# A change to a kernel

A Trainium2 kernel in Tile. Each change is traced through the code before it is run; then its result is given, and at the end why.

## The inputs

From the reference program:

~~~python
D_MODEL = 1024
BATCH = 1
SEQ = 1024
DEPTH = 2
N_HEADS_A = 8
HEAD_DIM_A = 64
KV_LATENT = 256
IDX_HEADS = 8
IDX_DIM = 64
TOPK_MAX = 256
Q_BLOCK = 128
SSM_D_INNER = 1024
SSM_HEADS = 16
SSM_HEAD_DIM = SSM_D_INNER // SSM_HEADS
SSM_GROUPS = 2
SSM_STATE = 128
SSM_CONV = 4
SSM_CHUNK = 128
SC_WIDTH = D_MODEL
SC_CONV = 3
D_FF = -(-8 * D_MODEL // (3 * 256)) * 256
EPS = 1e-6
A_SIZES = (N_HEADS_A * HEAD_DIM_A, KV_LATENT, IDX_HEADS * IDX_DIM, IDX_DIM, IDX_HEADS)
B_SIZES = (SSM_D_INNER, SSM_D_INNER + 2 * SSM_GROUPS * SSM_STATE, SSM_HEADS)
D_IN_EVEN = sum(A_SIZES) + sum(B_SIZES)
D_OUT_EVEN = N_HEADS_A * HEAD_DIM_A + SSM_D_INNER
kernel_name = "hybrid_dsa_ssd_shortconv_trunk"
_drawn_inputs = setup_inputs
def setup_inputs(seed: int = 0) -> dict:
    key = jax.random.key(seed)
    ks = jax.random.split(key, 32)
    def nrm(k, shape, fan_in):
        return jax.random.normal(k, shape, jnp.float32) * (fan_in ** -0.5)
    def gain(k, n):
        return 1.0 + 0.02 * jax.random.normal(k, (n,), jnp.float32)
    dt0 = jnp.exp(jax.random.uniform(ks[10], (SSM_HEADS,), jnp.float32, np.log(1e-3), np.log(1e-1)))
    return {
        "x": jax.random.normal(ks[0], (BATCH, SEQ, D_MODEL), jnp.float32),
        "l0_attn_norm": gain(ks[1], D_MODEL),
        "l0_in_w": nrm(ks[2], (D_MODEL, D_IN_EVEN), D_MODEL),
        "l0_kv_norm": gain(ks[3], KV_LATENT),
        "l0_w_uk": nrm(ks[4], (N_HEADS_A, HEAD_DIM_A, KV_LATENT), KV_LATENT),
        "l0_w_uv": nrm(ks[5], (N_HEADS_A, KV_LATENT, HEAD_DIM_A), KV_LATENT),
        "l0_conv_w": nrm(ks[6], (SSM_CONV, SSM_D_INNER + 2 * SSM_GROUPS * SSM_STATE), SSM_CONV),
        "l0_conv_b": 0.02 * jax.random.normal(ks[7], (SSM_D_INNER + 2 * SSM_GROUPS * SSM_STATE,), jnp.float32),
        "l0_dt_bias": dt0 + jnp.log(-jnp.expm1(-dt0)),
        "l0_A_log": jnp.log(jax.random.uniform(ks[8], (SSM_HEADS,), jnp.float32, 1.0, 16.0)),
        "l0_D": 1.0 + 0.1 * jax.random.normal(ks[9], (SSM_HEADS,), jnp.float32),
        "l0_ssm_norm": gain(ks[11], SSM_D_INNER),
        "l0_out_w": nrm(ks[12], (D_OUT_EVEN, D_MODEL), D_OUT_EVEN),
        "l0_ffn_norm": gain(ks[13], D_MODEL),
        "l0_w_gate": nrm(ks[14], (D_MODEL, D_FF), D_MODEL),
        "l0_w_up": nrm(ks[15], (D_MODEL, D_FF), D_MODEL),
        "l0_w_down": nrm(ks[16], (D_FF, D_MODEL), D_FF),
        "l1_conv_norm": gain(ks[17], D_MODEL),
        "l1_in_w": nrm(ks[18], (D_MODEL, 3 * SC_WIDTH), D_MODEL),
        "l1_conv_w": nrm(ks[19], (SC_CONV, SC_WIDTH), SC_CONV),
        "l1_out_w": nrm(ks[20], (SC_WIDTH, D_MODEL), SC_WIDTH),
        "l1_ffn_norm": gain(ks[21], D_MODEL),
        "l1_w_gate": nrm(ks[22], (D_MODEL, D_FF), D_MODEL),
        "l1_w_up": nrm(ks[23], (D_MODEL, D_FF), D_MODEL),
        "l1_w_down": nrm(ks[24], (D_FF, D_MODEL), D_FF),
        "final_norm": gain(ks[25], D_MODEL),
    }
def setup_inputs(seed=0):
    import zlib
    import numpy as np
    out = dict(_drawn_inputs(seed))
    spreads = {}
    factors = {'l0_kv_norm': 8.0,
     'l0_ssm_norm': 2.979,
     'l0_ffn_norm': 3.36,
     'l1_conv_norm': 2.775,
     'l1_ffn_norm': 5.833,
     'final_norm': 2.805}
    for name, (base, spread) in spreads.items():
        noise = np.random.default_rng([zlib.crc32(name.encode()), seed]).standard_normal(out[name].shape)
        drawn = base * np.exp(spread * noise) if base else spread * noise
        out[name] = __import__('jax').numpy.asarray(drawn.astype(out[name].dtype))
    for name, factor in factors.items():
        out[name] = (out[name] * factor).astype(out[name].dtype)
    return out
~~~

## The kernel

This version passes the check below. Parts that the changes do not touch are left out, as marked.

~~~python
from contextlib import ExitStack
import concourse.bass as bass
import concourse.tile as tile
from concourse import mybir
from concourse.masks import make_identity
from concourse._compat import with_exitstack
F32 = mybir.dt.float32
F32R = mybir.dt.float32r
BF16 = mybir.dt.bfloat16
I32 = mybir.dt.int32
AF = mybir.ActivationFunctionType
ALU = mybir.AluOpType
PSUM = bass.MemoryType.PSUM
DRAM = bass.MemoryType.DRAM
P = 128
T = 1024
D = 1024
KT = D // P
HF = 512
FF = 2816
NF = FF // P
EPS = 1e-6
NH = 8
HD = 64
CKV = 256
TOPK = 256
NB = T // P
BIG = 3.0e38
NEG = -1.0e30
def f32(ap):
    return ap.bitcast(F32)
class WStream:
    def __init__(self, nc, pool, ahead):
        self.nc, self.pool, self.ahead = nc, pool, ahead
        self.specs, self.made, self.pos = [], [], 0
    def add(self, key, pieces, nk, ncol):
        self.specs.append((key, pieces, nk, ncol))
    def _emit(self, i):
        nc = self.nc
        key, pieces, nk, ncol = self.specs[i]
        raw = self.pool.tile([P, nk, ncol], F32, name=f"wr{i}", tag="wr", bufs=3)
        for off, ap in pieces:
            n = ap.shape[1]
            nc.sync.dma_start(raw[:, :, off:off + n], ap.rearrange("(k p) m -> p k m", p=P))
        hi = self.pool.tile([P, nk, ncol], F32R, name=f"wh{i}", tag="wh", bufs=4)
        lo = self.pool.tile([P, nk, ncol], F32R, name=f"wl{i}", tag="wl", bufs=4)
        nc.scalar.copy(hi, raw)
        nc.gpsimd.tensor_tensor(lo, raw, f32(hi), op=ALU.subtract)
        self.made.append((hi, lo))
    def get(self, key):
        i = self.pos
        assert self.specs[i][0] == key, (self.specs[i][0], key)
        while len(self.made) <= min(i + self.ahead, len(self.specs) - 1):
            self._emit(len(self.made))
        self.pos += 1
        r = self.made[i]
        self.made[i] = None
        return r
class Trunk:
    def __init__(self, ctx, tc, a, out):
        self.ctx, self.tc, self.nc, self.a, self.out = ctx, tc, tc.nc, a, out
        self.n = 0
        self.cp = ctx.enter_context(tc.tile_pool(name="const", bufs=1))
        self.wp = ctx.enter_context(tc.tile_pool(name="wpool", bufs=1))
        self.sp = ctx.enter_context(tc.tile_pool(name="spool", bufs=1))
        self.pp = ctx.enter_context(tc.tile_pool(name="psum", bufs=1, space=PSUM))
        self.dp = ctx.enter_context(tc.tile_pool(name="dram", bufs=1, space=DRAM))
        self.w = WStream(self.nc, self.wp, 2)
        self.tp = None
    @staticmethod
    def zip(*gens):
        gens = list(gens)
        while gens:
            for g in list(gens):
                if next(g, 0) == 0:
                    gens.remove(g)
    def uid(self, s):
        self.n += 1
        return f"{s}_{self.n}"
    def s(self, dt=F32, shape=(P, HF), nm="s"):
        return self.sp.tile(list(shape), dt, name=self.uid(nm), tag="s", bufs=self.NS)
    def t(self, dt=F32, shape=(P, HF), nm="t"):
        if self.tp is None:
            return self.s(dt, shape, nm)
        return self.tp.tile(list(shape), dt, name=self.uid(nm), tag="t", bufs=self.NT)
    def c(self, shape, dt=F32, nm="c"):
        n = self.uid(nm)
        return self.cp.tile(list(shape), dt, name=n, tag=n)
    def sm(self, shape, dt=F32, nm="sm", bufs=3):
        return self.cp.tile(list(shape), dt, name=self.uid(nm), tag=nm, bufs=bufs)
    def ps(self, nm="ps"):
        return self.pp.tile([P, HF], F32, name=self.uid(nm), tag="ps", bufs=4)
    def mm(self, nm="mm"):
        return self.pp.tile([P, HF], F32, name=self.uid(nm), tag="mm", bufs=4)
    NS = 64
    NT = 11
    TKRATE = 1.6
    def mm3(self, out, terms):
        n = len(terms)
        for i, ((ah, al), (bh, bl)) in enumerate(terms):
            self.nc.tensor.matmul(out, ah, bh, start=i == 0, stop=False)
            self.nc.tensor.matmul(out, ah, bl, start=False, stop=False)
            self.nc.tensor.matmul(out, al, bh, start=False, stop=i == n - 1)
    def tr(self, out, in_, start):
        k = in_.shape[0]
        self.nc.tensor.matmul(out, in_, self.ident[:k, :k], is_transpose=True, start=True, stop=True)
    def split(self, hi, lo, src, eng=None):
        self.nc.scalar.copy(hi, src)
        (eng or self.nc.vector).tensor_tensor(lo, src, f32(hi), op=ALU.subtract)
    def consts(self):
        nc, a = self.nc, self.a
        self.ident = self.c([P, P])
        make_identity(nc, self.ident)
        self.ones = self.c([P, P])
        nc.vector.memset(self.ones, 1.0)
        self.tri = self.c([P, P])
        nc.gpsimd.affine_select(self.tri, self.ones, pattern=[[1, P]], compare_op=ALU.is_ge,
                                fill=0.0, base=0, channel_multiplier=-1)
        self.eps = self.c([P, 1])
        nc.vector.memset(self.eps, EPS)
    def vectors(self):
        nc, a = self.nc, self.a
        rows = [("attn", a["l0_attn_norm"], 8), ("ffn0", a["l0_ffn_norm"], 8), ("conv1", a["l1_conv_norm"], 8),
                ("ffn1", a["l1_ffn_norm"], 8), ("kv", a["l0_kv_norm"], 2), ("ssm", a["l0_ssm_norm"], 8),
                ("cb", a["l0_conv_b"], 12)]
        self.vec = {}
        def load(items, n):
            st = self.s(nm="vst")
            r = 0
            for key, ap, k in items:
                nc.sync.dma_start(st[r:r + k, :P], ap)
                self.vec[key] = r
                r += k
            pt = self.ps()
            self.tr(pt[:, :n], st[:n, :P], True)
            dst = self.c([P, n])
            nc.vector.tensor_copy(dst, pt[:, :n])
            return dst
        v1 = load([(k, ap.rearrange("(k p) -> k p", p=P), n) for k, ap, n in rows], sum(r[2] for r in rows))
        self.vt = {}
        r = 0
        for k, ap, n in rows:
            self.vt[k] = v1[:, r:r + n]
            r += n
        v2 = load([("cw0", a["l0_conv_w"].rearrange("j (k p) -> (j k) p", p=P), 48),
                   ("cw1", a["l1_conv_w"].rearrange("j (k p) -> (j k) p", p=P), 24)], 72)
        self.cw0 = v2[:, 0:48].rearrange("p (j k) -> p j k", j=4)
        self.cw1 = v2[:, 48:72].rearrange("p (j k) -> p j k", j=3)
        self.Dv = self.c([P, 8])
        dsrc = a["l0_D"].rearrange("(o k two) -> two o k", two=2, o=1)
        for i in range(2):
            nc.sync.dma_start(self.Dv[64 * i:64 * i + 64], dsrc[i].to_broadcast([64, 8]))
        self.dtb = self.c([P, 16])
        nc.sync.dma_start(self.dtb, a["l0_dt_bias"].rearrange("(o k) -> o k", o=1).to_broadcast([P, 16]))
        alog = self.c([P, 16])
        nc.sync.dma_start(alog, a["l0_A_log"].rearrange("(o k) -> o k", o=1).to_broadcast([P, 16]))
        self.expA = self.c([P, 16])
        nc.scalar.activation(self.expA, alog, AF.Exp)
    def plan(self):
        a, w = self.a, self.w
        W = a["l0_in_w"]
        def cols(x, c0, n):
            return [(0, x[:, c0:c0 + n])]
# ... lines 164 to 174 left out
        O = a["l0_out_w"]
        for hf in range(2):
# ... lines 177 to 188 left out
    XO = [8, 10, 0, 1, 2, 3, 9, 11, 4, 5, 6, 7]
# ... lines 190 to 206 left out
    def gemm(self, W, h, hf, m=P):
        ps = self.mm()
        Wh, Wl = W
        self.mm3(ps[:m], [((Wh[:, k, :], Wl[:, k, :]), h[k][hf]) for k in range(Wh.shape[1])])
        return ps
    def first_norm(self):
        nc, a = self.nc, self.a
        x = a["x"].rearrange("o t d -> (o t) d")
        h = [[None, None] for _ in range(KT)]
        for hf in range(2):
            xt = []
            ssq = self.sm([P, 4, 2], nm="ssq")
            for tb in range(4):
                row = []
                r0 = (hf * 4 + tb) * P
                for dh in range(2):
                    st = self.s(nm="xt")
                    nc.sync.dma_start(st, x[r0:r0 + P, dh * HF:(dh + 1) * HF])
                    junk = self.ps()
                    nc.scalar.activation(junk, st, AF.Square, accum_out=ssq[:, tb, dh:dh + 1])
                    row.append(st)
                xt.append(row)
            tot = self.sm([P, 4], nm="tot")
            nc.vector.tensor_add(tot, ssq[:, :, 0], ssq[:, :, 1])
            nc.scalar.activation(tot, tot, AF.Sqrt, bias=self.eps, scale=1.0 / D)
            rs = self.sm([P, 4], nm="rs")
            nc.vector.reciprocal(rs, tot)
            for tb in range(4):
                for dh in range(2):
                    nc.vector.tensor_scalar(xt[tb][dh], xt[tb][dh], rs[:, tb:tb + 1], None, op0=ALU.mult)
            for k in range(KT):
                pt = self.ps()
                for tb in range(4):
                    self.tr(pt[:, tb * P:(tb + 1) * P], xt[tb][k // 4][:, (k % 4) * P:(k % 4 + 1) * P], tb == 0)
                hi, lo = self.s(F32R, nm="hh"), self.s(F32R, nm="hl")
                wv = self.vt["attn"][:, k:k + 1]
                nc.scalar.activation(hi, pt, AF.Identity, scale=wv)
                nc.vector.scalar_tensor_tensor(lo, pt, wv, f32(hi), op0=ALU.mult, op1=ALU.subtract)
                h[k][hf] = (hi, lo)
        return h
    def misc(self, h):
        nc = self.nc
        W = self.w.get("misc")
        self.kd = []
        self.iw = self.c([P, NB, 8])
        self.dt = self.c([P, NB, 16])
        for hf in range(2):
            ps = self.gemm(W, h, hf, 88)
            kH, kL = self.s(F32R, nm="kH"), self.s(F32R, nm="kL")
            m = self.t(nm="misc")
            nc.scalar.copy(m[:88], ps[:88])
            nc.scalar.copy(kH[0:64], ps[0:64])
            nc.vector.tensor_tensor(kL[0:64], ps[0:64], f32(kH[0:64]), op=ALU.subtract)
            nc.sync.dma_start(f32(kH[64:128]), f32(kH[0:64]))
            nc.sync.dma_start(f32(kL[64:128]), f32(kL[0:64]))
            self.kd.append((kH, kL))
            pt = self.ps()
            for tb in range(4):
                self.tr(pt[:, tb * 88:(tb + 1) * 88], m[:88, tb * P:(tb + 1) * P], tb == 0)
            pv = pt[:, :352].rearrange("p (b c) -> p b c", c=88)
            nc.vector.tensor_scalar(self.iw[:, hf * 4:hf * 4 + 4], pv[:, :, 64:72], 8.0 ** -0.5, None, op0=ALU.mult)
            nc.vector.tensor_tensor(self.dt[:, hf * 4:hf * 4 + 4], pv[:, :, 72:88],
                                    self.dtb.unsqueeze(1).to_broadcast([P, 4, 16]), op=ALU.add)
    def stack(self, ps):
        nc = self.nc
        E, O, L = self.s(F32R, nm="stE"), self.s(F32R, nm="stO"), self.t(F32R, nm="stL")
        nc.scalar.copy(E[0:64], ps[0:64])
        nc.scalar.copy(O[64:128], ps[64:128])
        nc.vector.tensor_tensor(L[0:64], ps[0:64], f32(E[0:64]), op=ALU.subtract)
        nc.vector.tensor_tensor(L[64:128], ps[64:128], f32(O[64:128]), op=ALU.subtract)
        nc.sync.dma_start(f32(E[64:128]), f32(L[0:64]))
        nc.sync.dma_start(f32(O[0:64]), f32(L[64:128]))
        return E, O
    OFF = [sum((i + 1) * P for i in range(b)) for b in range(NB + 1)]
    def scores(self, h):
        nc = self.nc
        for j in range(4):
            W = self.w.get(("iq", j))
# ... lines 285 to 306 left out
    def blk(self, b):
        return self.sc[:, self.OFF[b]:self.OFF[b + 1]]
    def causal_fill(self, b, fill):
        d = self.sc[:, self.OFF[b] + b * P:self.OFF[b + 1]]
        self.nc.gpsimd.affine_select(d, d, pattern=[[-1, P]], compare_op=ALU.is_ge, fill=fill,
                                     base=0, channel_multiplier=1)
    def mslot(self, b):
        key = b if b in (7, 3) else max(b, 6 - b)
        if key not in self.mtile:
            self.mtile[key] = self.s(BF16, (P, T), nm="mask")
        n = (b + 1) * P
        return self.mtile[key][:, :n] if b == key else self.mtile[key][:, T - n:]
    def topk(self):
# ... lines 320 to 350 left out
        for bs, (cnt, kk, sgn, m) in zip(sets, st):
# ... lines 352 to 354 left out
            for i, b in enumerate(bs):
                n = (b + 1) * P
                X = self.blk(b)
# ... lines 358 to 363 left out
                pre = self.scp.tile([P, T], F32, name=self.uid("pre"), tag="pre", bufs=1)
# ... lines 365 to 374 left out
    def count(self, x, thr, op, out):
        n = x.shape[1]
        junk = self.junk[self.njunk % len(self.junk)]
        self.njunk += 1
        self.nc.vector.tensor_scalar(junk[:, :n], x, thr, 0.0, op0=op, op1=ALU.add, accum_out=out)
# ... lines 380 to 401 left out
    def dt_stage(self):
        nc = self.nc
        S = [P, P]
        x = self.dt.rearrange("p c h -> p (c h)")
        ax = self.t(shape=S)
        nc.vector.scalar_tensor_tensor(ax, x, -1.0, x, op0=ALU.mult, op1=ALU.max)
        u = self.t(shape=S)
        nc.scalar.activation(u, ax, AF.Exp, scale=-1.0)
        r = self.t(shape=S)
        nc.vector.tensor_scalar(ax, u, 2.0, None, op0=ALU.add)
        nc.vector.reciprocal(r, ax)
        z = self.t(shape=S)
        nc.vector.tensor_tensor(z, u, r, op=ALU.mult)
        nc.vector.tensor_tensor(ax, z, z, op=ALU.mult)
        nc.vector.tensor_scalar(u, ax, 1.0 / 15.0, None, op0=ALU.mult)
        for k in (13, 11, 9, 7, 5, 3):
            nc.vector.scalar_tensor_tensor(u, u, 1.0 / k, ax, op0=ALU.add, op1=ALU.mult)
        nc.vector.scalar_tensor_tensor(u, u, 1.0, z, op0=ALU.add, op1=ALU.mult)
        nc.vector.tensor_scalar(u, u, 2.0, None, op0=ALU.mult)
        nc.vector.scalar_tensor_tensor(x, x, 0.0, u, op0=ALU.max, op1=ALU.add)
        aa = self.t(shape=(P, NB, 16))
        nc.vector.scalar_tensor_tensor(aa, self.dt, -1.0, self.expA.unsqueeze(1).to_broadcast([P, NB, 16]),
                                       op0=ALU.mult, op1=ALU.mult)
        av = aa.rearrange("p c h -> p (c h)")
        pa = self.ps()
        nc.tensor.matmul(pa[:, :P], self.tri, av, start=True, stop=True)
        self.acs = self.c([P, NB, 16])
        acs = self.acs.rearrange("p c h -> p (c h)")
        nc.vector.tensor_copy(acs, pa[:, :P])
        pt = self.ps()
        nc.tensor.matmul(pt[:, :P], self.ones, av, start=True, stop=True)
        self.de = self.c([P, NB, 16])
        de = self.de.rearrange("p c h -> p (c h)")
        nc.vector.tensor_tensor(de, pt[:, :P], acs, op=ALU.subtract)
        nc.scalar.activation(de, de, AF.Exp)
        self.cd = self.c([P, NB, 16])
        nc.scalar.activation(self.cd.rearrange("p c h -> p (c h)"), pt[:, :P], AF.Exp)
        pb = self.ps()
        self.tr(pb[:, :P], acs, True)
        at = self.t(shape=S)
        nc.vector.tensor_copy(at, pb[:, :P])
        self.d_acs = self.dp.tile([P, P], F32, name="d_acs")
        nc.sync.dma_start(self.d_acs, at)
    def inproj_rest(self, h, side):
        nc = self.nc
        self.d_x = self.dp.tile([1536, T], F32, name="d_x")
        self.tail = self.c([P, 12, 3])
        self.d_z = self.dp.tile([1024, T], F32, name="d_z")
        self.d_q = [self.dp.tile([512, T], F32, name=f"d_q{i}") for i in range(2)]
        for j in self.XO:
            W = self.w.get(("xbc", j))
            for hf in range(2):
                ps = self.gemm(W, h, hf)
                r = self.s(nm="raw")
                nc.scalar.copy(r, ps)
                nc.sync.dma_start(self.d_x[j * P:(j + 1) * P, hf * HF:(hf + 1) * HF], r)
                if hf == 0:
                    nc.scalar.copy(self.tail[:, j], r[:, HF - 3:])
            side(1.0)
        for j in range(4):
            W = self.w.get(("q", j))
            for hf in range(2):
                ps = self.gemm(W, h, hf)
                hi, lo = self.s(F32R, nm="qh"), self.s(F32R, nm="ql")
                self.split(hi, lo, ps)
                for t, d in ((hi, self.d_q[0]), (lo, self.d_q[1])):
                    nc.sync.dma_start(d[j * P:(j + 1) * P, hf * HF:(hf + 1) * HF], f32(t))
            side(1.0)
        ck = [[None, None], [None, None]]
        for j in range(2):
            W = self.w.get(("ckv", j))
            for hf in range(2):
                ps = self.gemm(W, h, hf)
                r = self.s(nm="ckv")
                nc.scalar.copy(r, ps)
                ck[j][hf] = r
            side(1.0)
        while side(9.0):
            pass
        self.dt_stage()
        self.xbc = [{j: self.xbc_conv(j, 0) for j in self.XO}]
        for j in range(8):
            W = self.w.get(("z", j))
            for hf in range(2):
                ps = self.gemm(W, h, hf)
                r = self.s(nm="zs")
                nc.scalar.activation(r, ps, AF.Silu)
                nc.sync.dma_start(self.d_z[j * P:(j + 1) * P, hf * HF:(hf + 1) * HF], r)
        return ck
    def conv(self, acc, src, w, K, tail):
        nc = self.nc
        for s in range(1, K):
            wk = w[:, K - 1 - s]
            nc.vector.scalar_tensor_tensor(acc[:, s:], src[:, :HF - s], wk, acc[:, s:], op0=ALU.mult, op1=ALU.add)
            if tail is not None:
                nc.vector.scalar_tensor_tensor(acc[:, :s], tail[:, K - 1 - s:], wk, acc[:, :s],
                                               op0=ALU.mult, op1=ALU.add)
    def xbc_conv(self, j, hf):
        nc = self.nc
        r = self.t(nm="xraw")
        nc.sync.dma_start(r, self.d_x[j * P:(j + 1) * P, hf * HF:(hf + 1) * HF])
        acc = self.s(nm="xbc")
        nc.scalar.activation(acc, r, AF.Identity, bias=self.vt["cb"][:, j:j + 1], scale=self.cw0[:, 3, j:j + 1])
        self.conv(acc, r, self.cw0[:, :, j:j + 1], 4, self.tail[:, j] if hf else None)
        nc.scalar.activation(acc, acc, AF.Silu)
        return acc
    def ssd(self):
        self.yb = [[None, None] for _ in range(KT)]
        prev = [None, None]
        q1, q2 = [], []
        for c in range(NB):
            for g in range(2):
                if c % 4 == 0:
                    for k in range(4 * g, 4 * g + 4):
                        self.yb[k][c // 4] = (self.s(F32R, nm="ybh"), self.s(F32R, nm="ybl"))
                if q2:
                    self.ssd_c(*q2.pop(0))
                q1.append(self.ssd_a(g, c, self.xbc[c // 4]))
                if len(q1) > 1:
                    q2.append(self.ssd_b(prev, *q1.pop(0)))
                yield 1
        while q1 or q2:
            if q2:
                self.ssd_c(*q2.pop(0))
            if q1:
                q2.append(self.ssd_b(prev, *q1.pop(0)))
            yield 1
    @staticmethod
    def v8(ap):
        return ap.rearrange("p (h x) -> p h x", h=8)
    @staticmethod
    def v4(ap):
        return ap.rearrange("p (h x) -> p h x", h=4)
    def b8(self, tl, g, c):
        return tl[:, c, g * 8:g * 8 + 8].unsqueeze(2).to_broadcast([P, 8, 64])
    def ssd_a(self, g, c, xbc):
        nc, v4, v8 = self.nc, self.v4, self.v8
        cs = slice((c % 4) * P, (c % 4 + 1) * P)
        mm = nc.tensor.matmul
        B, C = xbc[8 + g], xbc[10 + g]
        xs = [xbc[4 * g + j][:, cs] for j in range(4)]
        r0 = c * 16 + g * 8
        pc = self.ps()
        mm(pc[:, :P], B[:, cs], C[:, cs], start=True, stop=True)
        cbm = self.sm([P, P], nm="cbm", bufs=3)
        nc.vector.tensor_tensor(cbm, pc[:, :P], self.tri, op=ALU.mult)
        M = []
        for q in range(2):
            L = self.s(nm="L")
            nc.sync.dma_start(v4(L), self.d_acs[r0 + 4 * q:r0 + 4 * q + 4].unsqueeze(0).to_broadcast([P, 4, P]))
            nc.gpsimd.tensor_tensor(v4(L), v4(L), self.acs[:, c, g * 8 + 4 * q:g * 8 + 4 * q + 4].unsqueeze(2)
                                    .to_broadcast([P, 4, P]), op=ALU.subtract)
            nc.scalar.activation(L, L, AF.Relu, scale=-1.0)
            nc.scalar.activation(L, L, AF.Exp, scale=-1.0)
            nc.vector.tensor_tensor(v4(L), v4(L), cbm.unsqueeze(1).to_broadcast([P, 4, P]), op=ALU.mult)
            M.append(L)
        px = self.ps()
        for j in range(4):
            self.tr(px[:, j * P:(j + 1) * P], xs[j], j == 0)
        xd = self.s(nm="xdt")
        nc.vector.tensor_tensor(v8(xd), v8(px), self.b8(self.dt, g, c), op=ALU.mult)
        sd = self.s(nm="sd")
        for j in range(4):
            nc.gpsimd.tensor_scalar(sd[:, j * P:(j + 1) * P], xs[j], self.Dv[:, g * 4 + j:g * 4 + j + 1], None,
                                    op0=ALU.mult)
        bt = xw = None
        if c < NB - 1:
            pb = self.ps()
            self.tr(pb[:, :P], B[:, cs], True)
            bt = self.sm([P, P], nm="bt", bufs=3)
            nc.scalar.copy(bt, pb[:, :P])
            xw = self.s(nm="xw")
            nc.gpsimd.tensor_tensor(v8(xw), v8(xd), self.b8(self.de, g, c), op=ALU.mult)
        EB = None
        if c > 0:
            EB = self.t(nm="EB")
            for e in range(2):
                nc.sync.dma_start(v4(EB)[64 * e:64 * e + 64],
                                  self.d_acs[r0:r0 + 8].rearrange("(j two) l -> two j l", two=2)[e]
                                  .unsqueeze(0).to_broadcast([64, 4, P]))
            nc.scalar.activation(EB, EB, AF.Exp)
        return g, c, C, M, xd, sd, bt, xw, EB
    def ssd_b(self, states, g, c, C, M, xd, sd, bt, xw, EB):
        nc, v4, v8 = self.nc, self.v4, self.v8
        cs = slice((c % 4) * P, (c % 4 + 1) * P)
        cl = slice(c * P, (c + 1) * P)
        mm = nc.tensor.matmul
        prev = states[g]
        py = self.mm()
        for h in range(8):
            mm(py[64 * (h % 2):64 * (h % 2) + 64, (h // 2) * P:(h // 2 + 1) * P], xd[:, h * HD:(h + 1) * HD],
               M[h // 4][:, (h % 4) * P:(h % 4 + 1) * P], start=True, stop=True)
        y = self.s(nm="y")
        if c > 0:
            po = self.mm()
            for j in range(4):
                js = slice(j * P, (j + 1) * P)
                mm(po[:, js], prev[:, js], C[:, cs], start=True, stop=True)
            nc.vector.tensor_tensor(y, po, EB, op=ALU.mult)
            nc.vector.tensor_tensor(sd, sd, y, op=ALU.add)
        nc.vector.tensor_tensor(y, py, sd, op=ALU.add)
        if c < NB - 1:
            pst = self.mm()
            mm(pst, bt, xw, start=True, stop=True)
            new = self.s(nm="st")
            if prev is None:
                nc.scalar.copy(new, pst)
            else:
                nc.gpsimd.tensor_tensor(v8(new), v8(prev), self.b8(self.cd, g, c), op=ALU.mult)
                nc.vector.tensor_tensor(new, pst, new, op=ALU.add)
            states[g] = new
        zs = self.t(nm="zsc")
        nc.sync.dma_start(v4(zs), self.d_z[g * 512:(g + 1) * 512, cl].rearrange("(j p) l -> p j l", p=P))
        nc.vector.tensor_tensor(y, y, zs, op=ALU.mult)
        nc.scalar.activation(zs, y, AF.Square)
        nc.vector.tensor_tensor(zs[:, :256], zs[:, :256], zs[:, 256:], op=ALU.add)
        nc.vector.tensor_tensor(zs[:, :P], zs[:, :P], zs[:, P:256], op=ALU.add)
        return g, c, y, zs
    def ssd_c(self, g, c, y, zs):
        nc, v4 = self.nc, self.v4
        cs = slice((c % 4) * P, (c % 4 + 1) * P)
        pn = self.ps()
        nc.tensor.matmul(pn[:, :P], self.ones, zs[:, :P], start=True, stop=True)
        rt = self.sm([P, P], nm="rt", bufs=3)
        nc.scalar.activation(rt, pn[:, :P], AF.Ln, bias=self.eps, scale=1.0 / 512)
        nc.scalar.activation(rt, rt, AF.Exp, scale=-0.5)
        nc.vector.tensor_tensor(v4(y), v4(y), rt.unsqueeze(1).to_broadcast([P, 4, P]), op=ALU.mult)
        for j in range(4):
            k = g * 4 + j
            hi, lo = self.yb[k][c // 4]
# ... lines 632 to 635 left out
    def outproj_b(self, hf):
        nc = self.nc
        x = self.a["x"].rearrange("o t d -> (o t) d")
        for j in range(8):
            Wh, Wl = self.w.get(("ob", hf, j))
            ps = self.mm()
            xt = self.s(nm="xt2")
            nc.sync.dma_start(xt.rearrange("p (b d) -> p b d", b=4),
                              x[hf * HF:(hf + 1) * HF, j * P:(j + 1) * P].rearrange("(b p) d -> p b d", p=P))
            for tb in range(4):
                nc.tensor.matmul(ps[:, tb * P:(tb + 1) * P], xt[:, tb * P:(tb + 1) * P], self.ident,
                                 is_transpose=True, start=tb == 0, stop=False)
            for k in range(KT):
                yh, yl = self.yb[k][hf]
                nc.tensor.matmul(ps, Wh[:, k], yh, start=False, stop=False)
                nc.tensor.matmul(ps, Wh[:, k], yl, start=False, stop=False)
                nc.tensor.matmul(ps, Wl[:, k], yh, start=False, stop=k == KT - 1)
            o = self.s(nm="x1")
            nc.scalar.copy(o, ps)
            nc.sync.dma_start(self.d_x1[j * P:(j + 1) * P, hf * HF:(hf + 1) * HF], o)
            yield 1
        for k in range(KT):
            self.yb[k][hf] = None
    def kv_stage(self, ck):
        nc, a = self.nc, self.a
        cn = [[None, None], [None, None]]
        for hf in range(2):
            sq = [self.s(nm="sq") for _ in range(2)]
            for k in range(2):
                nc.scalar.activation(sq[k], ck[k][hf], AF.Square)
            nc.vector.tensor_tensor(sq[0], sq[0], sq[1], op=ALU.add)
            rb = self.rsbcast(sq[0], 1.0 / CKV)
            for k in range(2):
                cn[k][hf] = self.scale_split(ck[k][hf], rb, self.vt["kv"][:, k:k + 1])
        uk = []
        for j in range(4):
            st = self.s(nm="uk")
            nc.sync.dma_start(st[:, :CKV], a["l0_w_uk"].rearrange("h d c -> (h d) c")[j * P:(j + 1) * P])
            uk.append(st)
        wk, wv = [], []
        for k in range(2):
            pt = self.ps()
            for j in range(4):
                self.tr(pt[:, j * P:(j + 1) * P], uk[j][:, k * P:(k + 1) * P], j == 0)
            hi, lo = self.s(F32R, nm="wkh"), self.s(F32R, nm="wkl")
            self.split(hi, lo, pt)
            wk.append((hi, lo))
            st = self.s(nm="uv")
            nc.sync.dma_start(st.rearrange("p (h d) -> p h d", h=8),
                              a["l0_w_uv"].rearrange("h c d -> c h d")[k * P:(k + 1) * P])
            hi, lo = self.s(F32R, nm="wvh"), self.s(F32R, nm="wvl")
            self.split(hi, lo, st)
            wv.append((hi, lo))
        self.d_k = [self.dp.tile([512, T], F32, name=f"d_k{i}") for i in range(2)]
        for j in range(4):
            js = slice(j * P, (j + 1) * P)
            for hf in range(2):
                ps = self.ps()
                self.mm3(ps, [((wk[k][0][:, js], wk[k][1][:, js]), cn[k][hf]) for k in range(2)])
                hi, lo = self.s(F32R, nm="kh"), self.s(F32R, nm="kl")
                self.split(hi, lo, ps)
                for t, d in ((hi, self.d_k[0]), (lo, self.d_k[1])):
                    nc.sync.dma_start(d[js, hf * HF:(hf + 1) * HF], f32(t))
        self.d_v = [self.dp.tile([T, 512], F32, name=f"d_v{i}") for i in range(2)]
        for sb in range(NB):
            ss = slice((sb % 4) * P, (sb % 4 + 1) * P)
            ps = self.ps()
            self.mm3(ps, [((cn[k][sb // 4][0][:, ss], cn[k][sb // 4][1][:, ss]), wv[k]) for k in range(2)])
            hi, lo = self.s(F32R, nm="vh"), self.s(F32R, nm="vl")
            self.split(hi, lo, ps)
            for t, d in ((hi, self.d_v[0]), (lo, self.d_v[1])):
                nc.sync.dma_start(d[sb * P:(sb + 1) * P], f32(t))
    def rsbcast(self, sq, scale):
        nc = self.nc
        ps = self.ps()
        nc.tensor.matmul(ps, self.ones, sq, start=True, stop=True)
        nc.scalar.activation(sq, ps, AF.Sqrt, bias=self.eps, scale=scale)
        nc.vector.reciprocal(sq, sq)
        return sq
    def scale_split(self, x, rb, wv):
        nc = self.nc
        tmp = self.t(nm="xn")
        nc.vector.tensor_tensor(tmp, x, rb, op=ALU.mult)
        hi, lo = self.s(F32R, nm="hh"), self.s(F32R, nm="hl")
        nc.scalar.activation(hi, tmp, AF.Identity, scale=wv)
        nc.vector.scalar_tensor_tensor(lo, tmp, wv, f32(hi), op0=ALU.mult, op1=ALU.subtract)
        return hi, lo
    def attention(self):
        nc = self.nc
        self.v = []
        for sb in range(NB):
            pair = []
            for d in self.d_v:
                t = self.s(F32R, nm="v")
                nc.sync.dma_start(f32(t), d[sb * P:(sb + 1) * P])
                pair.append(t)
            self.v.append(pair)
        self.ya = []
        d_rs = self.dp.tile([NH, NB, P], F32, name="d_rs")
        pend = None
        for hp in range(4):
            raw = [self.s(nm="oraw") for _ in range(2)]
            rsb = [self.t(nm="rsb") for _ in range(2)]
            for e in range(2):
                h = 2 * hp + e
                hd = self.head_load(h)
                for G in range(2):
                    pts = []
                    gens = [self.logits(h, G, hd, pts)]
                    if pend is not None:
                        gens.append(pend)
                    self.zip(*gens)
                    yield 1
                    pend = self.pv(h, G, pts, hd, raw, rsb, d_rs)
        for _ in pend:
            pass
# ... lines 752 to 755 left out
        for hf in range(2):
# ... lines 757 to 769 left out
    def logits(self, h, G, hd, pts):
        nc = self.nc
        q, kH, kL, sums = hd
        for ti in range(4):
# ... lines 774 to 795 left out
            yield 1
    def pv(self, h, G, pts, hd, raw, rsb, d_rs):
        nc = self.nc
        e = h % 2
# ... lines 800 to 828 left out
        rt = self.sm([NB, P], nm="rsT", bufs=2)
        nc.scalar.copy(rt, pr[:NB, :P])
        nc.sync.dma_start(d_rs[h], rt)
        for hf in range(2):
# ... lines 833 to 837 left out
        for hf in range(2):
# ... lines 839 to 843 left out
    def outproj_a(self):
        nc = self.nc
        self.x = [[None, None] for _ in range(KT)]
        for j in range(KT):
            for hf in range(2):
                st = self.s(nm="x")
                nc.sync.dma_start(st, self.d_x1[j * P:(j + 1) * P, hf * HF:(hf + 1) * HF])
                self.x[j][hf] = st
        U = [self.w.get(("oa", u)) for u in range(4)]
        for hf in range(2):
            for j in range(KT):
                Wh, Wl = U[j // 2]
                js = slice((j % 2) * P, (j % 2 + 1) * P)
                ps = self.mm()
                self.mm3(ps, [((Wh[:, k, js], Wl[:, k, js]), self.ya[k][hf]) for k in range(4)])
                self.resid(j, hf, ps)
    def resid(self, j, hf, ps, sq=True):
        nc = self.nc
        x = self.x[j][hf]
        nc.vector.tensor_tensor(x, ps, x, op=ALU.add)
        if sq:
            s = self.t(nm="sq")
            nc.scalar.activation(s, x, AF.Square)
            if j == 0:
                self.ssq = getattr(self, "ssq", {})
                self.ssq[hf] = s
            else:
                nc.vector.tensor_tensor(self.ssq[hf], self.ssq[hf], s, op=ALU.add)
    def norm(self, key):
        h = [[None, None] for _ in range(KT)]
        for hf in range(2):
            rb = self.rsbcast(self.ssq[hf], 1.0 / D)
            for k in range(KT):
                h[k][hf] = self.scale_split(self.x[k][hf], rb, self.vt[key][:, k:k + 1])
        return h
    def ffn(self, ly, h, chunks, final):
        nc = self.nc
        f = 0
        for ci, nf in enumerate(chunks):
            G = []
            for i in range(f, f + nf):
                Wg = self.w.get((ly, "g", i))
                Wu = self.w.get((ly, "u", i))
                row = []
                for hf in range(2):
                    pg = self.gemm(Wg, h, hf)
                    pu = self.gemm(Wu, h, hf)
                    sg = self.t(nm="sg")
                    nc.scalar.activation(sg, pg, AF.Silu)
                    nc.vector.tensor_tensor(sg, pu, sg, op=ALU.mult)
                    hi, lo = self.s(F32R, nm="gh"), self.s(F32R, nm="gl")
                    self.split(hi, lo, sg)
                    row.append((hi, lo))
                G.append(row)
            last = ci == len(chunks) - 1
            if last and final:
                self.down_final(ly, f, nf, G)
            elif last:
                U = [self.w.get((ly, "d", ci, u)) for u in range(4)]
                for hf in range(2):
                    for j in range(KT):
                        self.down(U[j // 2], j, hf, G, True)
            else:
                for u in range(4):
                    W = self.w.get((ly, "d", ci, u))
                    for j in (2 * u, 2 * u + 1):
                        for hf in range(2):
                            self.down(W, j, hf, G, False)
            f += nf
    def down(self, W, j, hf, G, sq):
        Wh, Wl = W
        js = slice((j % 2) * P, (j % 2 + 1) * P)
        ps = self.ps()
        self.mm3(ps, [((Wh[:, i, js], Wl[:, i, js]), G[i][hf]) for i in range(len(G))])
        self.resid(j, hf, ps, sq)
    def down_final(self, ly, f, nf, G):
        nc = self.nc
        U = [self.w.get((ly, "dt", i)) for i in range(f, f + nf)]
        fn = []
        for dh in range(2):
            t = self.t(nm="fn")
            nc.sync.dma_start(t, self.a["final_norm"].rearrange("(o d) -> o d", o=1)[:, dh * HF:(dh + 1) * HF]
                              .to_broadcast([P, HF]))
            fn.append(t)
        out = self.out.rearrange("o t d -> (o t) d")
        for tb in range(NB):
            hf, ts = tb // 4, slice((tb % 4) * P, (tb % 4 + 1) * P)
            pd = [self.ps(), self.ps()]
            ss = self.sm([P, 2], nm="fss", bufs=2)
            for dh in range(2):
                ds = slice(dh * HF, (dh + 1) * HF)
                for k in range(4):
                    nc.tensor.matmul(pd[dh][:, k * P:(k + 1) * P], self.x[dh * 4 + k][hf][:, ts], self.ident,
                                     is_transpose=True, start=k == 0, stop=False)
                for i in range(nf):
                    Wh, Wl = U[i]
                    gh, gl = G[i][hf]
                    nc.tensor.matmul(pd[dh], gh[:, ts], Wh[:, 0, ds], start=False, stop=False)
                    nc.tensor.matmul(pd[dh], gh[:, ts], Wl[:, 0, ds], start=False, stop=False)
                    nc.tensor.matmul(pd[dh], gl[:, ts], Wh[:, 0, ds], start=False, stop=i == nf - 1)
                jk = self.s(nm="jk")
                nc.scalar.activation(jk, pd[dh], AF.Square, accum_out=ss[:, dh:dh + 1])
            r = self.sm([P, 1], nm="fr", bufs=2)
            nc.vector.tensor_tensor(r, ss[:, 0:1], ss[:, 1:2], op=ALU.add)
            nc.scalar.activation(r, r, AF.Sqrt, bias=self.eps, scale=1.0 / D)
            nc.vector.reciprocal(r, r)
            for dh in range(2):
                o = self.s(nm="o")
                nc.vector.scalar_tensor_tensor(o, pd[dh], r, fn[dh], op0=ALU.mult, op1=ALU.mult)
                nc.sync.dma_start(out[tb * P:(tb + 1) * P, dh * HF:(dh + 1) * HF], o)
    def layer1(self, h):
        nc = self.nc
        d_x2 = self.dp.tile([D, T], F32, name="d_x2")
        for j in range(KT):
            for hf in range(2):
                nc.sync.dma_start(d_x2[j * P:(j + 1) * P, hf * HF:(hf + 1) * HF], self.x[j][hf])
        ys = []
        for j in range(KT):
            Wc, Wv, Wb = (self.w.get((n, j)) for n in ("c", "v", "b"))
            u = []
            for hf in range(2):
                pc = self.gemm(Wc, h, hf)
                pv = self.gemm(Wv, h, hf)
                s = self.s(nm="u")
                nc.scalar.copy(s, pc)
                nc.vector.tensor_tensor(s, pv, s, op=ALU.mult)
                u.append(s)
            accs = []
            for hf in range(2):
                acc = self.t(nm="cacc")
                nc.scalar.activation(acc, u[hf], AF.Copy, scale=self.cw1[:, 2, j:j + 1])
                accs.append(acc)
            for hf in range(2):
                self.conv(accs[hf], u[hf], self.cw1[:, :, j:j + 1], 3, u[0][:, HF - 2:] if hf else None)
            row = []
            for hf in range(2):
                pb = self.gemm(Wb, h, hf)
                nc.vector.tensor_tensor(accs[hf], pb, accs[hf], op=ALU.mult)
                hi, lo = self.s(F32R, nm="yh"), self.s(F32R, nm="yl")
                self.split(hi, lo, accs[hf], nc.gpsimd)
                row.append((hi, lo))
            ys.append(row)
        for j in range(KT):
            for hf in range(2):
                st = self.s(nm="x")
                nc.sync.dma_start(st, d_x2[j * P:(j + 1) * P, hf * HF:(hf + 1) * HF])
                self.x[j][hf] = st
        for j0 in (0, 4):
            U = [self.w.get(("o1", j)) for j in range(j0, j0 + 4)] if j0 else None
            if j0 == 0:
                for j in range(4):
                    W = self.w.get(("o1", j))
                    for hf in range(2):
                        self.resid(j, hf, self.gemm(W, ys, hf))
            else:
                for hf in range(2):
                    for j in range(4):
                        self.resid(4 + j, hf, self.gemm(U[j], ys, hf))
    def run(self):
        tc = self.tc
        self.plan()
        self.consts()
        self.vectors()
        scope = ExitStack()
        self.scp = scope.enter_context(tc.tile_pool(name="scores", bufs=1))
        self.sc = self.scp.tile([P, self.OFF[NB]], F32, name="sc")
        h = self.first_norm()
        self.misc(h)
        self.scores(h)
        tk = self.topk()
        left, acc = [True], [0.0]
        def side(k):
            acc[0] += k * self.TKRATE
            while left[0] and acc[0] >= 1.0:
                acc[0] -= 1.0
                if next(tk, 0) == 0:
                    left[0] = False
            return left[0]
        ck = self.inproj_rest(h, side)
        self.xbc.append({j: self.xbc_conv(j, 1) for j in self.XO})
        self.kv_stage(ck)
        del h
        scope.close()
        self.tp = self.ctx.enter_context(tc.tile_pool(name="tpool", bufs=1))
        self.d_x1 = self.dp.tile([D, T], F32, name="d_x1")
        ssd = self.ssd()
        for _ in range(11):
            next(ssd)
        self.zip(ssd, self.outproj_b(0))
        self.zip(self.outproj_b(1))
        self.zip(self.attention())
        self.outproj_a()
        self.ffn("l0", self.norm("ffn0"), self.CH0, False)
        self.layer1(self.norm("conv1"))
        self.ffn("l1", self.norm("ffn1"), self.CH1, True)
@with_exitstack
def trunk_kernel(ctx: ExitStack, tc: tile.TileContext, args: dict, out: bass.AP):
    Trunk(ctx, tc, args, out).run()
_INS = ["x", "l0_attn_norm", "l0_in_w", "l0_kv_norm", "l0_w_uk", "l0_w_uv", "l0_conv_w", "l0_conv_b",
        "l0_dt_bias", "l0_A_log", "l0_D", "l0_ssm_norm", "l0_out_w", "l0_ffn_norm", "l0_w_gate",
        "l0_w_up", "l0_w_down", "l1_conv_norm", "l1_in_w", "l1_conv_w", "l1_out_w", "l1_ffn_norm",
        "l1_w_gate", "l1_w_up", "l1_w_down", "final_norm"]
_OUTS = [((1, 1024, 1024), "float32")]
def kernel(**inputs):
    import numpy as _np
    import concourse.bacc as _bacc
    import concourse.tile as _tile
    from concourse import mybir as _mybir
    from concourse.bass_utils import run_bass_kernel_spmd as _run
    nc = _bacc.Bacc("TRN2", target_bir_lowering=False, num_devices=1)
    arrays, args = {}, {}
    for name in _INS:
        v = _np.ascontiguousarray(inputs[name])
        arrays[f"in_{name}_dram"] = v
        args[name] = nc.dram_tensor(f"in_{name}_dram", v.shape, _mybir.dt.from_np(v.dtype), kind="ExternalInput").ap()
    shape, dtype = _OUTS[0]
    out = nc.dram_tensor("out_0_dram", shape, _mybir.dt.from_np(_np.dtype(dtype)), kind="ExternalOutput").ap()
# ... lines 1061 to 1065 left out
~~~

## The check

Each version is built for the chip and then run in the instruction-level simulator with its race detector on. The run must end, and the outputs must be finite and agree with the reference within bounds. A version can fail by a data race, a semaphore race, a deadlock, NaN or inf, wrong values, a read of memory that it has not written, or a refusal by the build. The simulator fills memory that was never written with NaN and refuses most reads of bytes that still belong to an earlier tile. Tile gives a tile its slot at its first write; tiles of one tag take their slots in the order in which the code first writes them, while other ready work may be reordered; a deadlock over slots is found when the kernel is built. The race detector takes semaphore waits and drains, with what follows from them, as order. Queue order serves between TensorE's matmuls and transposes, except in the row-tile case below; on another engine it does not order a compute instruction's write after an earlier compute instruction's read, whatever the distance. It also counts as data races, when nothing orders them, two engines on one PSUM bank and 32-partition quadrant, reads included; two matmuls from different row tiles of one tiling mode into one bank and quadrant; and two Pool instructions in which different Q7 cores both read or both write the same 16 partitions, the cores being counted from each operand's start partition. A wait on an engine's compute instruction covers its earlier compute instructions. Most reads of SBUF or PSUM bytes last written under another tensor's name are refused, padding included.

## Change 1, to the kernel above

~~~diff
--- before.py
+++ after.py
@@ -80,9 +80,13 @@
     def s(self, dt=F32, shape=(P, HF), nm="s"):
         return self.sp.tile(list(shape), dt, name=self.uid(nm), tag="s", bufs=self.NS)
     def t(self, dt=F32, shape=(P, HF), nm="t"):
-        if self.tp is None:
+        if self.NT == 0:
             return self.s(dt, shape, nm)
         return self.tp.tile(list(shape), dt, name=self.uid(nm), tag="t", bufs=self.NT)
+    def x_(self, dt=F32, nm="x"):
+        return self.tp.tile([P, HF], dt, name=self.uid(nm), tag="x", bufs=4)
+    def r_(self, dt=F32, nm="r"):
+        return self.tp.tile([P, HF], dt, name=self.uid(nm), tag="r", bufs=3)
     def c(self, shape, dt=F32, nm="c"):
         n = self.uid(nm)
         return self.cp.tile(list(shape), dt, name=n, tag=n)
@@ -92,8 +96,8 @@
         return self.pp.tile([P, HF], F32, name=self.uid(nm), tag="ps", bufs=4)
     def mm(self, nm="mm"):
         return self.pp.tile([P, HF], F32, name=self.uid(nm), tag="mm", bufs=4)
-    NS = 64
-    NT = 11
+    NS = 58
+    NT = 0
     TKRATE = 1.6
     def mm3(self, out, terms):
         n = len(terms)
@@ -452,7 +456,7 @@
             W = self.w.get(("xbc", j))
             for hf in range(2):
                 ps = self.gemm(W, h, hf)
-                r = self.s(nm="raw")
+                r = self.x_(nm="raw")
                 nc.scalar.copy(r, ps)
                 nc.sync.dma_start(self.d_x[j * P:(j + 1) * P, hf * HF:(hf + 1) * HF], r)
                 if hf == 0:
@@ -462,7 +466,7 @@
             W = self.w.get(("q", j))
             for hf in range(2):
                 ps = self.gemm(W, h, hf)
-                hi, lo = self.s(F32R, nm="qh"), self.s(F32R, nm="ql")
+                hi, lo = self.x_(F32R, nm="qh"), self.x_(F32R, nm="ql")
                 self.split(hi, lo, ps)
                 for t, d in ((hi, self.d_q[0]), (lo, self.d_q[1])):
                     nc.sync.dma_start(d[j * P:(j + 1) * P, hf * HF:(hf + 1) * HF], f32(t))
@@ -479,12 +483,14 @@
         while side(9.0):
             pass
         self.dt_stage()
-        self.xbc = [{j: self.xbc_conv(j, 0) for j in self.XO}]
+        self.xbc = [{}, {}]
+        for g in range(2):
+            self.xbc_half(g, 0)
         for j in range(8):
             W = self.w.get(("z", j))
             for hf in range(2):
                 ps = self.gemm(W, h, hf)
-                r = self.s(nm="zs")
+                r = self.x_(nm="zs")
                 nc.scalar.activation(r, ps, AF.Silu)
                 nc.sync.dma_start(self.d_z[j * P:(j + 1) * P, hf * HF:(hf + 1) * HF], r)
         return ck
@@ -496,9 +502,12 @@
             if tail is not None:
                 nc.vector.scalar_tensor_tensor(acc[:, :s], tail[:, K - 1 - s:], wk, acc[:, :s],
                                                op0=ALU.mult, op1=ALU.add)
+    def xbc_half(self, g, hf):
+        for j in (8 + g, 10 + g, 4 * g, 4 * g + 1, 4 * g + 2, 4 * g + 3):
+            self.xbc[hf][j] = self.xbc_conv(j, hf)
     def xbc_conv(self, j, hf):
         nc = self.nc
-        r = self.t(nm="xraw")
+        r = self.r_(nm="xraw")
         nc.sync.dma_start(r, self.d_x[j * P:(j + 1) * P, hf * HF:(hf + 1) * HF])
         acc = self.s(nm="xbc")
         nc.scalar.activation(acc, r, AF.Identity, bias=self.vt["cb"][:, j:j + 1], scale=self.cw0[:, 3, j:j + 1])
@@ -519,6 +528,8 @@
                 q1.append(self.ssd_a(g, c, self.xbc[c // 4]))
                 if len(q1) > 1:
                     q2.append(self.ssd_b(prev, *q1.pop(0)))
+                    if q2[-1][1] == 3:
+                        self.xbc_half(q2[-1][0], 1)
                 yield 1
         while q1 or q2:
             if q2:
@@ -543,7 +554,7 @@
         r0 = c * 16 + g * 8
         pc = self.ps()
         mm(pc[:, :P], B[:, cs], C[:, cs], start=True, stop=True)
-        cbm = self.sm([P, P], nm="cbm", bufs=3)
+        cbm = self.sm([P, P], nm="cbm", bufs=2)
         nc.vector.tensor_tensor(cbm, pc[:, :P], self.tri, op=ALU.mult)
         M = []
         for q in range(2):
@@ -560,7 +571,7 @@
             self.tr(px[:, j * P:(j + 1) * P], xs[j], j == 0)
         xd = self.s(nm="xdt")
         nc.vector.tensor_tensor(v8(xd), v8(px), self.b8(self.dt, g, c), op=ALU.mult)
-        sd = self.s(nm="sd")
+        sd = self.t(nm="sd")
         for j in range(4):
             nc.gpsimd.tensor_scalar(sd[:, j * P:(j + 1) * P], xs[j], self.Dv[:, g * 4 + j:g * 4 + j + 1], None,
                                     op0=ALU.mult)
@@ -568,7 +579,7 @@
         if c < NB - 1:
             pb = self.ps()
             self.tr(pb[:, :P], B[:, cs], True)
-            bt = self.sm([P, P], nm="bt", bufs=3)
+            bt = self.sm([P, P], nm="bt", bufs=2)
             nc.scalar.copy(bt, pb[:, :P])
             xw = self.s(nm="xw")
             nc.gpsimd.tensor_tensor(v8(xw), v8(xd), self.b8(self.de, g, c), op=ALU.mult)
@@ -591,7 +602,7 @@
         for h in range(8):
             mm(py[64 * (h % 2):64 * (h % 2) + 64, (h // 2) * P:(h // 2 + 1) * P], xd[:, h * HD:(h + 1) * HD],
                M[h // 4][:, (h % 4) * P:(h % 4 + 1) * P], start=True, stop=True)
-        y = self.s(nm="y")
+        y = self.t(nm="y")
         if c > 0:
             po = self.mm()
             for j in range(4):
@@ -622,7 +633,7 @@
         cs = slice((c % 4) * P, (c % 4 + 1) * P)
         pn = self.ps()
         nc.tensor.matmul(pn[:, :P], self.ones, zs[:, :P], start=True, stop=True)
-        rt = self.sm([P, P], nm="rt", bufs=3)
+        rt = self.sm([P, P], nm="rt", bufs=2)
         nc.scalar.activation(rt, pn[:, :P], AF.Ln, bias=self.eps, scale=1.0 / 512)
         nc.scalar.activation(rt, rt, AF.Exp, scale=-0.5)
         nc.vector.tensor_tensor(v4(y), v4(y), rt.unsqueeze(1).to_broadcast([P, 4, P]), op=ALU.mult)
@@ -639,7 +650,7 @@
         for j in range(8):
             Wh, Wl = self.w.get(("ob", hf, j))
             ps = self.mm()
-            xt = self.s(nm="xt2")
+            xt = self.x_(nm="xt2")
             nc.sync.dma_start(xt.rearrange("p (b d) -> p b d", b=4),
                               x[hf * HF:(hf + 1) * HF, j * P:(j + 1) * P].rearrange("(b p) d -> p b d", p=P))
             for tb in range(4):
@@ -650,7 +661,7 @@
                 nc.tensor.matmul(ps, Wh[:, k], yh, start=False, stop=False)
                 nc.tensor.matmul(ps, Wh[:, k], yl, start=False, stop=False)
                 nc.tensor.matmul(ps, Wl[:, k], yh, start=False, stop=k == KT - 1)
-            o = self.s(nm="x1")
+            o = self.x_(nm="x1")
             nc.scalar.copy(o, ps)
             nc.sync.dma_start(self.d_x1[j * P:(j + 1) * P, hf * HF:(hf + 1) * HF], o)
             yield 1
@@ -891,7 +902,8 @@
                     sg = self.t(nm="sg")
                     nc.scalar.activation(sg, pg, AF.Silu)
                     nc.vector.tensor_tensor(sg, pu, sg, op=ALU.mult)
-                    hi, lo = self.s(F32R, nm="gh"), self.s(F32R, nm="gl")
+                    alloc = self.t if hf else self.s
+                    hi, lo = alloc(F32R, nm="gh"), alloc(F32R, nm="gl")
                     self.split(hi, lo, sg)
                     row.append((hi, lo))
                 G.append(row)
@@ -964,7 +976,7 @@
             for hf in range(2):
                 pc = self.gemm(Wc, h, hf)
                 pv = self.gemm(Wv, h, hf)
-                s = self.s(nm="u")
+                s = self.t(nm="u")
                 nc.scalar.copy(s, pc)
                 nc.vector.tensor_tensor(s, pv, s, op=ALU.mult)
                 u.append(s)
@@ -979,7 +991,7 @@
             for hf in range(2):
                 pb = self.gemm(Wb, h, hf)
                 nc.vector.tensor_tensor(accs[hf], pb, accs[hf], op=ALU.mult)
-                hi, lo = self.s(F32R, nm="yh"), self.s(F32R, nm="yl")
+                hi, lo = self.s(F32R, nm="yh"), (self.t if hf else self.s)(F32R, nm="yl")
                 self.split(hi, lo, accs[hf], nc.gpsimd)
                 row.append((hi, lo))
             ys.append(row)
@@ -1006,6 +1018,7 @@
         self.vectors()
         scope = ExitStack()
         self.scp = scope.enter_context(tc.tile_pool(name="scores", bufs=1))
+        self.tp = scope.enter_context(tc.tile_pool(name="tpool1", bufs=1))
         self.sc = self.scp.tile([P, self.OFF[NB]], F32, name="sc")
         h = self.first_norm()
         self.misc(h)
@@ -1020,11 +1033,12 @@
                     left[0] = False
             return left[0]
         ck = self.inproj_rest(h, side)
-        self.xbc.append({j: self.xbc_conv(j, 1) for j in self.XO})
         self.kv_stage(ck)
         del h
         scope.close()
-        self.tp = self.ctx.enter_context(tc.tile_pool(name="tpool", bufs=1))
+        scope = ExitStack()
+        self.tp = scope.enter_context(tc.tile_pool(name="tpool2", bufs=1))
+        self.NT = 11
         self.d_x1 = self.dp.tile([D, T], F32, name="d_x1")
         ssd = self.ssd()
         for _ in range(11):
@@ -1032,6 +1046,9 @@
         self.zip(ssd, self.outproj_b(0))
         self.zip(self.outproj_b(1))
         self.zip(self.attention())
+        scope.close()
+        self.tp = self.ctx.enter_context(tc.tile_pool(name="tpool3", bufs=1))
+        self.NT = 18
         self.outproj_a()
         self.ffn("l0", self.norm("ffn0"), self.CH0, False)
         self.layer1(self.norm("conv1"))
~~~

### Trace

1. The hunks in order.
 - `t()` falls back to `s()` when `NT == 0`. New `x_` (tag "x", 4 slots) and `r_` (tag "r", 3 slots) come from `self.tp`.
 - `NS` goes 64 to 58 and `NT` 11 to 0.
 - "raw", "qh", "ql", "zs", "xt2" and "x1" move from tag s to tag x. "xraw" moves to tag r.
 - `self.xbc` becomes two dicts filled by `xbc_half(g, hf)`. Half 1 is built inside `ssd` after `ssd_b` of c = 3.
 - "cbm", "bt" and "rt" go from 3 slots to 2.
 - "sd", "y" and "u" move to tag t. Half-1 "gh"/"gl" and half-1 "yl" move to tag t.
 - `run` opens tpool1 beside scores, then tpool2 (`NT = 11`), then tpool3 (`NT = 18`) after attention.

2. Does every helper find a pool? `self.tp` is tpool1 before `first_norm`, and `NT` is 0 there, so `t()` goes to tag s as before. `x_` and `r_` use tpool1 in `inproj_rest`, then tpool2 in `xbc_half(.., 1)` and `outproj_b`. The scope closes tpool1 and then scores, last opened first. No x or r tile crosses a close: raw, qh, ql and zs end in DMAs into DRAM tiles of `self.dp`, and `r` ends inside `xbc_conv`. Closed.

3. Is half 1 of `xbc` written before it is read? With item = 2c + g, trip i runs `ssd_c` of i-2, `ssd_a` of i and `ssd_b` of i-1.
 - Trip 7 (c = 3, g = 1) runs `ssd_b` of item 6 = (0, 3), so `xbc_half(0, 1)` fills 8, 10, 0, 1, 2, 3.
 - Trip 8 runs `ssd_a(0, 4, self.xbc[1])`, which reads `xbc[8]`, `xbc[10]` and `xbc[0..3]`: present. Its `ssd_b` of item 7 = (1, 3) then fills 9, 11, 4 to 7.
 - Trip 9 reads exactly those.
 `ssd_b` returns `g, c, y, zs`, so `q2[-1][1]` is c and `q2[-1][0]` is g. The tail comes from `self.tail`, a const tile, and `d_x` was written in phase 1. Order and names hold.

4. Can the 2-slot tags stall? "cbm" is used only inside `ssd_a`, and "rt" only inside `ssd_c`. "bt" spans `ssd_a(i)` to `ssd_b(i)`: at `ssd_a(i)` bt(i-1) and bt(i) are live, two in all; bt(i-2) was last read in the preceding trip's `ssd_b`. Closed.

5. Tag t in `ssd`, 11 slots. At `ssd_a(i)`: sd and EB of i-1 and of i are 4. `ssd_b(i-1)` adds y and zs for 6. `ssd_c(i-2)` has already read the older y and zs. The limit is not approached.

6. Tag s in `ssd`, 58 slots. Masks: `mslot` gives keys 7, 3, 6, 5, 4, so 5 tiles. yb tiles get slots at first write in `ssd_c`; from trip 11 both halves hold 32. xbc holds 12: at trips 7 and 8 each group's six old tiles have had their last read (`C` in `ssd_b`) before its six new ones. Items i and i-1 hold two L, xd and xw each, 8. States hold 2. The sum is 59 at the first write of xw(i), one over 58. Is this a deadlock? The next releases are M and xd of i-1, last read by the py matmuls in `ssd_b(i-1)`. Those read xd(i-1) and M(i-1), both already written, and write an "mm" PSUM tile; they need no new s tile and nothing from item i. Other ready work may pass the waiting xw write, so they run and return three slots. `new` comes later in code order, by which time these are free. The wait is finite; it closes on `mm(py[...], xd[:, h * HD:...], M[h // 4]...)`.

7. Tag s in phase 1. `inproj_rest` before z: h 32, masks 5, ck 4, xbc 12 are 53; even with kd 4 still held, 57. The `dt_stage` temporaries end before the first `xbc` write, and the raw, q, z and xraw tiles are gone from the tag. `kv_stage` carries xbc 12 in place of 24: 12 + 5 + ck 4 + cn 8 + uk 4 + wk 4 + wv 4 is 41 plus temporaries. `first_norm` holds 32 + 16. Parts of `scores` and `topk` are left out and are not guessed at.

8. Tags x and r. xt and o alternate over 4 slots, each freed by its own matmul or store. qh and ql take two per half, freed by DMAs. Each r is freed by its own `conv`. No cycle shows.

9. FFN. x 16 + h 32 + G. The passing code had 64 slots, which at four G tiles per i bounds a chunk at 4. The chunk list is left out. Now G takes 8 in s, for 56, and 8 in t; with sg, two ssq and one square that is about 12 of 18. `down_final` adds two fn to t, and jk and o to s after h is dead. Fits.

10. `layer1`. h 32 + yh 16 + half-0 yl 8 = 56 in s. Tag t: half-1 yl 8, two u, two cacc = 12. The x reload follows the last gemm on h, so the 32 slots of h come free. In the resid phase t holds 8 yl, 2 ssq and 1 square. Fits.

11. Does any tile cross the close of tpool2? `self.ssq` is first made in `outproj_a`, after `self.tp` becomes tpool3. raw is s, and rsb is used within `pv`, drained before the close. The lines that make `self.ya` are left out; sixteen pieces could not all sit in an 11-slot tag. The attention share of tag s shrinks to 58, and its working tiles are partly unseen, so a stall there cannot be ruled out from the page.

12. Space, in bytes per partition. Phase 2 had 131072 + 22528 = 153600. It now has 58 × 2048 = 118784, plus t 22528, x 8192 and r 6144, making 155648. Phase 3 is 118784 + 36864, the same. Phase 1 is 118784 + sc 18432 + pre 4096 + 14336, also 155648. Const drops 3 × 512. Net growth is 512. Weights at 4 KiB units take 45056, and the const tiles in sight about 9280: 209984 against about 212992 usable (the Trainium skill's SBUF page: 224 KiB less 16 KiB of scratch). About 3 KiB remains for unseen const and scores tiles. The full total cannot be formed.

13. New operands. `nc.gpsimd.tensor_scalar` on sd stays SBUF to SBUF. `split` with gpsimd on a t-tag yl is SBUF. No PSUM operand reaches Pool, and PSUM tags are unchanged. Moving tiles between tags changes no arithmetic, and Tile tracks the new slots' dependencies.

14. Weighing. Nothing certain fails. The riskiest place is tag s in `ssd`, 59 wanted against 58, closed by the py matmuls that free M and xd without a new slot. Attention's unseen s use and the 512-byte growth remain as possible faults, a slot deadlock ranking first. The forecast is that the version passes.

Verdict before the run: it passes the check (chance of passing: 79 in 100).

### Result

The version passed the check.

## Why change 1 passed

A near version deadlocked:

~~~text
DeadlockException: Deadlock detected!
Tile yh_2455_14445 (needed by I-14447, InstTensorCopy from kernel.py::112) is waiting for a slot of tag 's' of pool 'spool' (bufs=58); all of that tag's slots are held by hh_2311_12976, hh_2314_12982, hh_2317_12988, hh_2320_12994, hh_2323_13000, hh_2326_13006, hh_2329_13012, hh_2332_13018, hh_2336_13028, hh_2339_13034, hh_2342_13040, hh_2345_13046, hh_2348_13052, hh_2351_13058, hh_2354_13064, hh_2357_13070, hl_2312_12977, hl_2315_12983, hl_2318_12989, hl_2321_12995, hl_2324_13001, hl_2327_13007, hl_2330_13013, hl_2333_13019, hl_2337_13029, hl_2340_13035, hl_2343_13041, hl_2346_13047, hl_2349_1 [cut]
[cut]
~~~

From that version to this one:

~~~diff
--- before.py
+++ after.py
@@ -977,5 +977,5 @@
                 pc = self.gemm(Wc, h, hf)
                 pv = self.gemm(Wv, h, hf)
-                s = self.s(nm="u")
+                s = self.t(nm="u")
                 nc.scalar.copy(s, pc)
                 nc.vector.tensor_tensor(s, pv, s, op=ALU.mult)
@@ -992,5 +992,5 @@
                 pb = self.gemm(Wb, h, hf)
                 nc.vector.tensor_tensor(accs[hf], pb, accs[hf], op=ALU.mult)
-                hi, lo = self.s(F32R, nm="yh"), self.s(F32R, nm="yl")
+                hi, lo = self.s(F32R, nm="yh"), (self.t if hf else self.s)(F32R, nm="yl")
                 self.split(hi, lo, accs[hf], nc.gpsimd)
                 row.append((hi, lo))
~~~

The easiest place to break is `layer1`. All of `h` (16 pairs, 32 tiles) must stay until the `Wb` gemms of the last `j`, and all of `ys` until the `resid` gemms after that loop, so neither group can release the other.

With every `yh` and `yl` in tag s, each `j` adds four tiles, so after `j` = 6 the demand is 32 + 28 = 60, and 62 with the last `j`'s two `u`; only then do the last `Wb` gemms begin to free `h`. `NS = 64` held that; 58 cannot.

The near version shows it. After `hl_2358`, each `j` uses 14 ids, so `yh_2455` is `j` = 6, second half. By then 32 + 24 + 2 = 58 tiles are held, and `split`'s copy needs another. The visible holders are `hh` and `hl`; the list is cut, so the y tiles among them follow from the code.

`(self.t if hf else self.s)(F32R, nm="yl")` moves eight `yl` to tag t, leaving 32 + 14 + 7 = 53 after `j` = 6, and 32 + 16 + 8 = 56 even if none of `h` were freed before the last y tiles. That line decides. Moving `u` to `self.t` removes two short-lived tiles from s; alone it would still leave 60 (not run). Tag t then needs at most 8 + 2 + 2 = 12 of 18. The rule is slot lifetime, from the code and the message. The deadlock arises at build, so no program reaches a chip.

The trace in hindsight. The forecast was right. Step 10 decided it: "32 + yh 16 + half-0 yl 8 = 56 in s" is the count the near version lacks, though it is an upper bound. Step 14 ranked `ssd` as riskiest; its 59 against 58 recounts correctly, and the pass is consistent with step 6's release by the py matmuls.

Three steps contain a number that is too high or too strict. Step 7: "`first_norm` holds 32 + 16"; half 0's eight `xt` are finished before the last of `h`, so at most 32 + 8 = 40. Step 10: "56 in s" adds tiles that are never held together, since each half's last `Wb` gemm frees 16 of `h` before that half's last `yh`; the peak is 53. Its 12 for tag t is likewise 11, because the two `u` end in `conv` before the last `yl`. Step 9: 64 slots bound a chunk at 4 only while `h` must stay; in a last chunk each half's last `Wu` gemm frees 16 of `h` first, so 5 would fit.

Steps 7, 9, 11 and 12 left `scores`, `topk`, the chunk list, attention's s use and the full space total open because of left-out lines. The pass settles these for this build.

To carry over. When a tag's slot count is cut and tiles move to another tag, add up for each loop the tiles that must be held together at its peak, here `h` and the part of `ys` made by then in `layer1`, and compare that sum with the new `bufs`.
